# Transformer layer with retention, latent attention, cross-attention and routed experts

A Trainium2 kernel in Tile, and a series of changes to it. Each change is traced through the code, then its result is given.

The kernel runs one layer in phases: input projections and rotary tables, four retention heads, latent causal attention, output projection, cross-attention, routing and 32 experts with an overflow loop. Most phases work through eight blocks of 128 tokens, and many intermediate results pass between phases through DRAM tiles. Most large projections split both operands into a high and a low F32R part and add three TensorE products in PSUM, while ScalarE and VectorE copy results out and do the elementwise work. SBUF pools are nested, so a later pool takes the space of one that has closed, and every tag has a fixed number of slots. The framework orders engines through tile dependencies: a slot goes to its next tile only when all accessors of the earlier one are done.

## The inputs

The reference program's inputs, by name, type and shape:

~~~text
x: float32 [1, 1024, 1024]
mem: float32 [1, 256, 1024]
positions: int32 [1, 1024]
attn_norm_g: float32 [1, 1024]
w_in: float32 [1, 1024, 2496]
mla_q_norm_g: float32 [1, 256]
mla_w_uq: float32 [1, 256, 768]
mla_kv_norm_g: float32 [1, 128]
mla_w_ukv: float32 [1, 128, 1024]
mla_q_qk_g: float32 [1, 192]
mla_k_qk_g: float32 [1, 192]
ret_gn_g: float32 [1, 512]
w_out: float32 [1, 1024, 1024]
cross_norm_g: float32 [1, 1024]
mem_norm_g: float32 [1, 1024]
cross_w_q: float32 [1, 1024, 1024]
cross_w_kv: float32 [1, 1024, 2048]
cross_q_qk_g: float32 [1, 256]
cross_k_qk_g: float32 [1, 256]
cross_w_o: float32 [1, 1024, 1024]
moe_norm_g: float32 [1, 1024]
router_w_group: float32 [1, 1024, 4]
router_b_group: float32 [1, 4]
router_w_expert: float32 [1, 1024, 32]
router_b_expert: float32 [1, 32]
expert_w_gate: float32 [1, 32, 1024, 256]
expert_w_up: float32 [1, 32, 1024, 256]
expert_w_down: float32 [1, 32, 256, 1024]
~~~

## The kernel

This version passes the check below. Parts that the changes do not touch are left out, as marked.

~~~python
import math
from contextlib import ExitStack
import numpy as np
import concourse.bass as bass
import concourse.tile as tile
from concourse import mybir
from concourse._compat import with_exitstack
import concourse._compat as _compat
def _quiet(msg, *args, **kwargs):
    pass
_compat.warn_once_per_call_stack = _quiet
_compat.log.warn_once_per_call_stack = _quiet
try:
    bass.log.warn_once_per_call_stack = _quiet
except Exception:
    pass
F32 = mybir.dt.float32
F32R = mybir.dt.float32r
BF = mybir.dt.bfloat16
I32 = mybir.dt.int32
AF = mybir.ActivationFunctionType
OP = mybir.AluOpType
AX = mybir.AxisListType
PSUM = bass.MemoryType.PSUM
DRAM = bass.MemoryType.DRAM
S = 1024
D = 1024
NT = 8
EPS = 1e-6
NE = 32
FF = 256
CAP = 128
OUT_ROWS = S + 128
NCHUNK = -(-S // CAP)
NH = 4
WB = 4
RAWB = 8
HB = 8
TWO_PI = 2.0 * math.pi
# ... lines 40 to 42 left out
MAGIC = 1.5 * 2 ** 23
PI_IN = 3.1415925
def shape_constants():
# ... lines 46 to 52 left out
    j = np.arange(128)
    c["tri"] = (j[:, None] <= j[None, :]).astype(np.float32)
    c["neg"] = np.where(j[None, :] <= j[:, None], 0.0, -1e30).astype(np.float32)
    c["dec"] = np.stack([dn, up], 1).astype(np.float32).reshape(NT, 128, 2 * NH).transpose(1, 0, 2).copy()
# ... lines 57 to 62 left out
    f = np.float32(10000.0) ** (-np.arange(half, dtype=np.float32) / np.float32(half))
    c["freq"] = np.broadcast_to(f.astype(np.float32), (128, half)).copy()
    return c
_CONSTS = shape_constants()
_CONST_NAMES = ["ident", "tri", "neg", "dec", "freq", "tok", "slot", "pick"]
class Layer:
    def __init__(self, tc, a, out, dbg=None, stop=None):
        self.tc, self.nc, self.a, self.out, self.dbg, self.stop = tc, tc.nc, a, out, dbg or {}, stop
    def slot(self, shape, dtype=F32, name="t", bufs=2):
        return self.P.tile(shape, dtype, name=name, tag=name, bufs=bufs)
    def small(self, shape, name, dtype=F32, bufs=2):
        return self.sm.tile(shape, dtype, name=name, tag=name, bufs=bufs)
    def bank(self, role, n=512):
        t = self.ps.tile([128, 512], F32, name="ps_" + role, tag=role, bufs=self.banks[role])
        return t[:, :n]
    def psum(self, **banks):
        assert sum(banks.values()) <= 8
        self.banks = banks
        return self.tc.tile_pool(name="ps_" + "_".join(banks), bufs=1, space=PSUM, reuse_waits="tile")
    def mm3(self, out, sH, sL, mH, mL, start, stop):
        mm = self.nc.tensor.matmul
        mm(out, sH, mH, start=start, stop=False)
        mm(out, sH, mL, start=False, stop=False)
        mm(out, sL, mH, start=False, stop=stop)
    def split(self, H, L, src, scale=None):
        nc = self.nc
        if scale is None:
            nc.scalar.activation(H, src, AF.Copy)
            nc.vector.tensor_tensor(L, src, H.bitcast(F32), OP.subtract)
        else:
            nc.scalar.activation(H, src, AF.Copy, scale=scale)
            nc.vector.scalar_tensor_tensor(L, src, scale, H.bitcast(F32), OP.mult, OP.subtract)
    def transposes(self, dst, src, n):
        for i in range(n):
            self.nc.tensor.transpose(dst[:, i * 128:(i + 1) * 128], src[:, i * 128:(i + 1) * 128], self.ident)
    def rsqrt(self, out, v):
        sh = list(v.shape)
        e = self.mhalf[:, :1].to_broadcast(sh) if len(sh) == 2 else self.mhalf[:, :1, None].to_broadcast(sh)
        self.nc.gpsimd.tensor_tensor(out, v, e, OP.pow)
    def wpiece(self, srcs, n, gains, name):
        raw = self.wtile().rearrange("p (k n) -> p k n", k=2)
        H = self.W.tile([128, 2, 512], F32R, name="wh", tag="wh", bufs=WB)
        L = self.W.tile([128, 2, 512], F32R, name="wl", tag="wl", bufs=WB)
# ... lines 106 to 112 left out
        else:
            for i in range(len(srcs)):
                self.split(H[:, i, :n], L[:, i, :n], raw[:, i, :n], gains[i])
        return [(H[:, i, :n], L[:, i, :n]) for i in range(len(srcs))]
    def wchunk(self, w, n, gain, nk=8):
        r = []
        for k in range(0, nk, 2):
            ks = [k, k + 1] if k + 1 < nk else [k]
            r += self.wpiece([w(i) for i in ks], n, None if gain is None else [gain[:, i:i + 1] for i in ks], "w")
        return r
    def project(self, out, xt, w):
        n = len(w)
        for k in range(n):
            self.mm3(out, xt[k][0], xt[k][1], w[k][0], w[k][1], k == 0, k == n - 1)
    def dump(self, name, ap):
        if name in self.dbg:
            self.nc.sync.dma_start(self.dbg[name], ap)
    def constants(self):
        nc, a, sm = self.nc, self.a, self.sm
        self.ident = sm.tile([128, 128], F32, name="ident", bufs=1)
        nc.sync.dma_start(self.ident, a["c_ident"])
        self.mhalf = sm.tile([128, 1], F32, name="mhalf", bufs=1)
        nc.gpsimd.memset(self.mhalf, -0.5)
        warm = sm.tile([128, 1], F32, name="warm", bufs=1)
        nc.gpsimd.tensor_tensor(warm, self.mhalf, self.mhalf, OP.mult)
        nc.gpsimd.tensor_tensor(warm, warm, self.mhalf, OP.pow)
        self.gain = {}
        self.load_gain("attn_norm_g", 8)
    def late_constants(self):
        nc, a, sm = self.nc, self.a, self.sm
        self.tri = sm.tile([128, 128], F32, name="tri", bufs=1)
        nc.sync.dma_start(self.tri, a["c_tri"])
        negf = self.slot([128, 128], name="negf", bufs=1)
        nc.sync.dma_start(negf, a["c_neg"])
        self.negb = sm.tile([128, 128], BF, name="negb", bufs=1)
        nc.vector.tensor_copy(self.negb, negf)
        self.identb = sm.tile([128, 128], BF, name="identb", bufs=1)
        nc.vector.tensor_copy(self.identb, self.ident)
        self.dec = sm.tile([128, NT, 2, NH], F32, name="dec", bufs=1)
        nc.sync.dma_start(self.dec.rearrange("p t s h -> p t (s h)"), a["c_dec"])
        for g, n in (("mla_q_norm_g", 2), ("mla_kv_norm_g", 1), ("cross_norm_g", 8), ("mem_norm_g", 8)):
            self.load_gain(g, n)
        self.pos_tables()
    def load_gain(self, name, n):
        t = self.sm.tile([128, n], F32, name=name, bufs=1)
        self.nc.sync.dma_start(t, self.a[name][0].rearrange("(k p) -> p k", p=128))
        self.gain[name] = t
    def pos_tables(self):
        nc, a, sm = self.nc, self.a, self.sm
        pi = sm.tile([128, NT], I32, name="posi", bufs=1)
        nc.sync.dma_start(pi, a["positions"][0].rearrange("(t p) -> p t", p=128))
        pf = sm.tile([128, NT], F32, name="posf", bufs=1)
        nc.vector.tensor_copy(pf, pi)
        fr = sm.tile([128, 64], F32, name="freq", bufs=1)
        nc.sync.dma_start(fr, a["c_freq"])
        ang = self.slot([128, NT, 64], name="ang", bufs=1)
        for t in range(NT):
            nc.vector.tensor_scalar(ang[:, t], fr, pf[:, t:t + 1], None, OP.mult)
        self.cos = self.slot([128, NT, 64], name="cos", bufs=1)
        sn = self.slot([128, NT, 64], name="sn", bufs=1)
        for dst, sh in ((self.cos, math.pi / 2), (sn, 0.0)):
            n = self.slot([128, NT, 64], name="n", bufs=1)
            nc.vector.tensor_scalar(n, ang, 1.0 / TWO_PI, MAGIC + sh / TWO_PI if sh == 0.0 else 0.25, OP.mult, OP.add)
            if sh:
                nc.vector.tensor_scalar(n, n, MAGIC, None, OP.add)
            nc.vector.tensor_scalar(n, n, MAGIC, None, OP.subtract)
            red = self.slot([128, NT, 64], name="red", bufs=1)
            fl = lambda x: x.rearrange("p t c -> p (t c)")
            nc.vector.scalar_tensor_tensor(fl(red), fl(n), -C1, fl(ang), OP.mult, OP.add)
            nc.vector.scalar_tensor_tensor(fl(red), fl(n), -C2, fl(red), OP.mult, OP.add)
            nc.vector.scalar_tensor_tensor(fl(red), fl(n), -C3, fl(red), OP.mult, OP.add)
            nc.vector.tensor_scalar(red, red, sh, PI_IN, OP.add, OP.min)
            nc.vector.tensor_scalar(red, red, -PI_IN, None, OP.max)
            nc.scalar.activation(dst, red, AF.Sin)
        ms = self.slot([128, NT, 64], name="ms", bufs=1)
        nc.vector.tensor_scalar(ms, sn, -1.0, None, OP.mult)
        self.sin = [ms, sn]
        self.mla_tables()
    def mla_tables(self):
# ... lines 192 to 194 left out
        for name in ("mla_q_qk_g", "mla_k_qk_g"):
# ... lines 196 to 199 left out
            nc.sync.dma_start(gn, g[0:128][:, None])
            gg.append(gn)
            C = self.tab.tile([128, NT, 2, 32], F32, name="C" + name, bufs=1)
            Sn = self.tab.tile([128, NT, 2, 32], F32, name="S" + name, bufs=1)
# ... lines 204 to 208 left out
        self.ggn = sm.tile([128, 1], F32, name="ggn", bufs=1)
        nc.vector.tensor_tensor(self.ggn, gg[0], gg[1], OP.mult)
    def split_T(self, src, m, name, bufs):
        H = self.slot([128, 512], F32R, name + "H", bufs)
        L = self.slot([128, 512], F32R, name + "L", bufs)
        self.split(H[:, :m * 128], L[:, :m * 128], src)
        return [(H[:, i * 128:(i + 1) * 128], L[:, i * 128:(i + 1) * 128]) for i in range(m)]
    def to_T(self, src, nblk, name, bufs, role="tr"):
        xt = []
        for b in range(0, nblk, 4):
            m = min(4, nblk - b)
            tr = self.bank(role)
            self.transposes(tr, src[:, b * 128:(b + m) * 128], m)
            xt += self.split_T(tr[:, :m * 128], m, name, bufs)
        return xt
    def to_T1(self, src, m, name, bufs, vector=False, role="tr"):
        tr = self.bank(role)
        self.transposes(tr, src, m)
        t = self.slot([128, 512], F32, name, bufs)
        if vector:
            self.nc.vector.tensor_copy(t[:, :m * 128], tr[:, :m * 128])
        else:
            self.nc.scalar.activation(t[:, :m * 128], tr[:, :m * 128], AF.Copy)
        return [t[:, i * 128:(i + 1) * 128] for i in range(m)]
    def square(self, acc, src, scale=1.0):
        n = 1
        for k in src.shape[1:]:
            n *= k
        junk = self.sm.tile([128, 512], BF, name="junk", tag="junk", bufs=1)
        j = junk[:, :n]
        self.nc.scalar.activation(j, src, AF.Square, accum_out=acc, scale=scale)
    def inv_rms(self, out, ss, n, tag):
        v = self.small(list(ss.shape), "v_" + tag)
        self.nc.vector.tensor_scalar(v, ss, 1.0 / n, EPS, OP.mult, OP.add)
        self.rsqrt(out, v)
    def wtile(self, name="raw"):
        return self.W.tile([128, 1024], F32, name=name, tag="raw", bufs=3)
    def phase_a(self):
        nc, a, sm = self.nc, self.a, self.sm
        x = a["x"][0]
        self.ss1 = sm.tile([128, NT], F32, name="ss1", bufs=1)
        self.ssx = sm.tile([128, NT, 2], F32, name="ssx", bufs=1)
        self.r1 = sm.tile([128, NT], F32, name="r1", bufs=1)
# ... lines 252 to 254 left out
        for tb in range(NT):
            xt = self.wtile("xin")
            nc.sync.dma_start(xt, x[tb * 128:(tb + 1) * 128, :])
            for i in range(2):
                self.square(self.ssx[:, tb, i:i + 1], xt[:, i * 512:(i + 1) * 512])
            self.xT.append(self.to_T(xt, 8, "xT", 2 * NT))
            if tb == 0:
                wc = self.wchunk(lambda k: w_in[k * 128:(k + 1) * 128, 0:448], 448, self.gain["attn_norm_g"])
# ... lines 263 to 268 left out
        self.css = sm.tile([128, NT, 4], F32, name="css", bufs=1)
        for tb in range(NT):
            p = self.bank("pj", 448)
            self.project(p, self.xT[tb], wc)
            c = self.slot([128, 448], name="c", bufs=3)
# ... lines 274 to 279 left out
    def phase_b(self):
        nc, a, sm = self.nc, self.a, self.sm
        w_in = a["w_in"][0]
        r2 = sm.tile([128, NT], F32, name="r2", bufs=1)
        nc.vector.tensor_tensor(r2, self.r1, self.r1, OP.mult)
        vs = sm.tile([128, NT, NH], F32, name="vs", bufs=1)
        nc.vector.tensor_tensor(vs, self.dec[:, :, 0, :], r2[:, :, None].to_broadcast([128, NT, NH]), OP.mult)
        os = sm.tile([128, NT, NH], F32, name="os", bufs=1)
        nc.vector.tensor_tensor(os, self.dec[:, :, 1, :], self.r1[:, :, None].to_broadcast([128, NT, NH]), OP.mult)
        rh = sm.tile([128, NT], F32, name="rh", bufs=1)
        nc.vector.tensor_scalar(rh, self.r1, 0.5, None, OP.mult)
        for h in range(NH):
# ... lines 292 to 298 left out
            for tb in range(NT):
                p = self.bank("pj")
                self.project(p, self.xT[tb], wc)
                tg = self.small([128, 128], "tg")
                nc.scalar.activation(tg, p[:, 384:512], AF.Tanh, scale=rh[:, tb:tb + 1])
                nc.vector.scalar_tensor_tensor(sg[tb // 4][:, tb % 4], tg, 1.0, p[:, 384:512], OP.add, OP.mult)
                wk = self.slot([128, 512], name="wk", bufs=3)
                w2 = self.slot([128, 512], name="w2", bufs=3)
                v = w2[:, 256:384]
                nc.scalar.activation(v, p[:, 256:384], AF.Copy, scale=vs[:, tb, h:h + 1])
                y = p[:, :256].rearrange("p (q s c) -> p q s c", q=2, s=2)
                t1 = wk[:, :256].rearrange("p (q s c) -> p q s c", q=2, s=2)
                nc.vector.tensor_tensor(t1, y, self.cos[:, tb, None, None, :].to_broadcast([128, 2, 2, 64]), OP.mult)
                qk = wk[:, 256:].rearrange("p (q s c) -> p q s c", q=2, s=2)
                for s in range(2):
                    nc.vector.tensor_tensor(qk[:, :, s], y[:, :, 1 - s],
                                            self.sin[s][:, tb, None, :].to_broadcast([128, 2, 64]), OP.mult)
                qkf = wk[:, 256:]
                nc.vector.tensor_tensor(qkf, qkf, wk[:, :256], OP.add)
                tr = self.bank("tr")
                self.transposes(tr, qkf, 2)
                qkT = w2[:, :256]
                nc.scalar.activation(qkT, tr[:, :256], AF.Copy)
                sc = self.bank("sc")
                nc.tensor.matmul(sc[:, :128], qkT[:, 128:], qkT[:, :128], start=True, stop=True)
                sT = w2[:, 384:]
                nc.vector.tensor_tensor(sT, sc[:, :128], self.tri, OP.mult)
                o = sc[:, 128:256]
                if tb:
                    nc.tensor.matmul(o, qkT[:, :128], ssb, start=True, stop=False)
# ... lines 329 to 344 left out
            for tb in range(NT):
# ... lines 346 to 348 left out
                if tb % 4 == 3:
                    rows = slice((tb - 3) * 128, (tb + 1) * 128)
                    for dst in [self.mrd] + ([self.dbg["mixr"]] if "mixr" in self.dbg else []):
                        nc.sync.dma_start(dst[rows, h * 128:(h + 1) * 128].rearrange("(t p) c -> p t c", p=128),
                                          mixr[tb // 4])
    def rope_mla(self, out, y, tb, name, heads):
        nc = self.nc
        C, Sn = self.rt[name]
        t1 = self.small([128, heads, 2, 32], "rt%d" % heads)
        nc.vector.tensor_tensor(t1, y, C[:, tb, None].to_broadcast([128, heads, 2, 32]), OP.mult)
        for s in range(2):
            nc.vector.tensor_tensor(out[:, :, s], y[:, :, 1 - s], Sn[:, tb, s, None, :].to_broadcast([128, heads, 32]),
                                    OP.mult)
        nc.vector.tensor_tensor(out, out, t1, OP.add)
    def phase_c(self):
# ... lines 364 to 366 left out
        wuq = [self.wpiece([wq[k * 128:(k + 1) * 128, i * 384:(i + 1) * 384] for k in range(2)], 384,
                           [gq[:, 0:1], gq[:, 1:2]], "uq") for i in range(2)]
        wukv = self.wpiece([wkv[:, i * 512:(i + 1) * 512] for i in range(2)], 512, [gkv, gkv], "ukv")
        cs = sm.tile([128, NT, 2], F32, name="cs", bufs=1)
        for i, n in enumerate((256, 128)):
            self.inv_rms(cs[:, :, i], self.css[:, :, i], n, "cs")
        KN = [self.slot([128, NH, S], F32R, "KN%d" % i, 1) for i in range(2)]
        KR = [self.slot([128, 2, S], F32R, "KR%d" % i, 1) for i in range(2)]
        V = []
        def prepare(tb):
            tk = slice(tb * 128, (tb + 1) * 128)
            c = self.slot([128, 448], name="c", bufs=3)
            nc.sync.dma_start(c, self.cd[tk, :])
            nc.vector.tensor_scalar(c[:, :256], c[:, :256], cs[:, tb, 0:1], None, OP.mult)
            nc.vector.tensor_scalar(c[:, 256:384], c[:, 256:384], cs[:, tb, 1:2], None, OP.mult)
            cT = self.to_T(c, 3, "cT", 2, "trp")
            st = self.small([128, 8], "st8")
            kn = self.slot([128, NH, 128], name="kn")
            vn = self.slot([128, NH, 128], F32, "vn", NT)
            for i in range(2):
                p = self.bank("pj")
                self.mm3(p, cT[2][0], cT[2][1], wukv[i][0], wukv[i][1], True, True)
                p = p.rearrange("p (h s c) -> p h s c", h=2, s=2)
                for h in range(2):
                    self.square(st[:, 4 + 2 * i + h:5 + 2 * i + h], p[:, h, 0])
                nc.scalar.activation(vn[:, 2 * i:2 * i + 2], p[:, :, 1], AF.Copy)
                nc.scalar.activation(kn[:, 2 * i:2 * i + 2], p[:, :, 0], AF.Copy)
            V.append(vn)
            nc.vector.tensor_tensor(st[:, 4:8], st[:, 4:8], self.css[:, tb, 2:3].to_broadcast([128, 4]), OP.add)
            qT = []
            for i in range(2):
                p = self.bank("pj", 384)
                self.project(p, cT[:2], wuq[i])
                p = p.rearrange("p (h c) -> p h c", h=2)
                for h in range(2):
                    self.square(st[:, 2 * i + h:2 * i + h + 1], p[:, h])
                q = self.slot([128, 3, 128], name="qn")
                nc.scalar.activation(q[:, :2], p[:, :, :128], AF.Copy)
                self.rope_mla(q[:, 2].rearrange("p (h s c) -> p h s c", h=2, s=2),
                              p[:, :, 128:].rearrange("p h (s c) -> p h s c", s=2), tb, "mla_q_qk_g", 2)
                tr = self.bank("trp")
                self.transposes(tr, q.rearrange("p k c -> p (k c)"), 3)
                H = self.slot([128, 3, 128], F32R, name="qTH", bufs=4)
                L = self.slot([128, 3, 128], F32R, name="qTL", bufs=4)
                self.split(H, L, tr[:, :384].rearrange("p (k c) -> p k c", k=3))
                qT.append((H, L))
            f = self.small([128, 8], "f8")
            self.inv_rms(f, st, 192, "f8")
            fq = self.small([128, 4], "fq")
            nc.vector.tensor_scalar(fq, f[:, :4], 192 ** -0.5, None, OP.mult)
            for h in range(NH):
                nc.vector.tensor_scalar(kn[:, h], kn[:, h], f[:, 4 + h:5 + h], None, OP.mult)
            krt = self.slot([128, 512], name="krt")
            kr1 = krt[:, 256:320].rearrange("p (h s c) -> p h s c", h=1, s=2)
            self.rope_mla(kr1, c[:, None, 384:448].rearrange("p h (s c) -> p h s c", s=2), tb, "mla_k_qk_g", 1)
            kr = krt[:, :256].rearrange("p (h c) -> p h c", h=NH)
            nc.vector.tensor_tensor(kr, kr1.rearrange("p h s c -> p h (s c)").to_broadcast([128, NH, 64]),
                                    f[:, 4:8, None].to_broadcast([128, NH, 64]), OP.mult)
            tr = self.bank("trp")
            self.transposes(tr, kn.rearrange("p k c -> p (k c)"), 4)
            self.split(KN[0][:, :, tk], KN[1][:, :, tk], tr.rearrange("p (k c) -> p k c", k=4), self.ggn)
            tr = self.bank("trp")
            self.transposes(tr, kr.rearrange("p k c -> p (k c)"), 2)
            self.split(KR[0][:, :, tk], KR[1][:, :, tk], tr[:, :256].rearrange("p (k c) -> p k c", k=2))
            return qT, fq
        def attend(tb, qT, fq):
            tk = slice(tb * 128, (tb + 1) * 128)
            nk = tb + 1
            groups = {5: [(0, 384), (384, 640)]}.get(nk) or [(k, min(k + 512, nk * 128)) for k in range(0, nk * 128, 512)]
            ng = len(groups)
            po = self.bank("po")
            for h in range(NH):
                i, hh = divmod(h, 2)
                qH, qL = qT[i]
                rows = slice(64 * hh, 64 * hh + 64)
                mx = self.small([128, 4], "mx")
                sc = []
                for g, (k0, k1) in enumerate(groups):
                    s = self.bank("sc")
                    sn = s[:, :k1 - k0]
                    self.mm3(sn, qH[:, hh], qL[:, hh], KN[0][:, h, k0:k1], KN[1][:, h, k0:k1], True, False)
                    self.mm3(sn, qH[rows, 2], qL[rows, 2], KR[0][rows, i, k0:k1], KR[1][rows, i, k0:k1], False,
                             g < ng - 1)
                    if g == ng - 1:
                        nc.tensor.matmul(s[:, k1 - k0 - 128:k1 - k0], self.identb, self.negb, start=False, stop=True)
                    nc.vector.tensor_reduce(mx[:, g:g + 1], sn, axis=AX.X, op=OP.max)
                    sc.append((sn, k0, k1))
                if ng == 2:
                    nc.vector.tensor_tensor(mx[:, 0:1], mx[:, 0:1], mx[:, 1:2], OP.max)
                nb = self.small([128, 1], "nb")
                nc.vector.scalar_tensor_tensor(nb, mx[:, 0:1], -1.0, fq[:, h:h + 1], OP.mult, OP.mult)
                su = self.small([128, 2], "su")
                P = []
                for g, (sn, k0, k1) in enumerate(sc):
                    pt = self.slot([128, 512], name="P", bufs=6)
                    nc.scalar.activation(pt[:, :k1 - k0], sn, AF.Exp, bias=nb, scale=fq[:, h:h + 1],
                                         accum_out=su[:, g:g + 1])
                    P.append(pt)
                if ng == 2:
                    nc.vector.tensor_tensor(su[:, 0:1], su[:, 0:1], su[:, 1:2], OP.add)
                rc = self.small([128, 1], "rc")
                nc.vector.reciprocal(rc, su[:, 0:1])
                PT = []
                for g, (sn, k0, k1) in enumerate(sc):
                    n = k1 - k0
                    nc.vector.tensor_scalar(P[g][:, :n], P[g][:, :n], rc, None, OP.mult)
                    PT += self.to_T1(P[g], n // 128, "PT", 6)
                for kb in range(nk):
                    nc.tensor.matmul(po[:, h * 128:(h + 1) * 128], V[kb][:, h], PT[kb], start=(kb == 0),
                                     stop=(kb == nk - 1))
            oa = self.slot([128, NH, 128], name="oa")
            nc.scalar.activation(oa, po.rearrange("p (h c) -> p h c", h=NH), AF.Copy)
            for dst in [self.mad] + ([self.dbg["mixa"]] if "mixa" in self.dbg else []):
                nc.sync.dma_start(dst.rearrange("(h v) t -> v h t", h=NH)[:, :, tk], oa)
        pre = [prepare(0)]
        for tb in range(NT):
            if tb + 1 < NT:
                pre.append(prepare(tb + 1))
            attend(tb, *pre[tb])
    def phase_d(self):
        nc, a, sm = self.nc, self.a, self.sm
        x = a["x"][0]
        go = sm.tile([128, 8], F32, name="go", bufs=1)
        nc.vector.memset(go[:, :4], 1.0)
        nc.sync.dma_start(go[:, 4:8], a["ret_gn_g"][0].rearrange("(k p) -> p k", p=128))
        self.sx1 = sm.tile([128, NT, 2], F32, name="sx1", bufs=1)
        w = a["w_out"][0]
        oT = [None] * NT
        self.x1T = [[] for _ in range(NT)]
        for c in range(2):
            cols = slice(c * 512, (c + 1) * 512)
            wc = self.wchunk(lambda k: w[k * 128:(k + 1) * 128, cols], 512, go)
            for tb in range(NT):
                rows = slice(tb * 128, (tb + 1) * 128)
                if c == 0:
                    ma = self.slot([128, NH, 128], name="ma")
                    nc.sync.dma_start(ma, self.mad.rearrange("(h v) t -> v h t", h=NH)[:, :, rows])
                    mr = self.slot([128, 512], name="mr")
                    nc.sync.dma_start(mr, self.mrd[rows, :])
                    oT[tb] = self.split_T(ma.rearrange("p h c -> p (h c)"), 4, "oT", 2 * NT)
                    oT[tb] += self.to_T(mr, 4, "oT", 2 * NT)
                xr = self.slot([128, 512], name="xr", bufs=4)
                nc.sync.dma_start(xr, x[rows, cols])
                p = self.bank("pj")
                self.project(p, oT[tb], wc)
                nc.vector.tensor_tensor(xr, p, xr, OP.add)
                nc.sync.dma_start(self.x1d[rows, cols], xr)
                self.square(self.sx1[:, tb, c:c + 1], xr)
                P, self.P = self.P, self.X
                self.x1T[tb] += self.to_T(xr, 4, "x1T", 2 * NT)
                self.P = P
                if "x1" in self.dbg:
                    nc.sync.dma_start(self.dbg["x1"][rows, cols], xr)
        self.rx1 = sm.tile([128, NT], F32, name="rx1", bufs=1)
        t = self.small([128, NT], "t8")
        nc.vector.tensor_tensor(t, self.sx1[:, :, 0], self.sx1[:, :, 1], OP.add)
        self.inv_rms(self.rx1, t, D, "rx1")
    def phase_e0(self):
        nc, a, sm = self.nc, self.a, self.sm
        gg = []
        for name in ("cross_q_qk_g", "cross_k_qk_g"):
            g = self.small([128, 2], "g_" + name, bufs=1)
            nc.sync.dma_start(g, a[name][0].rearrange("(k p) -> p k", p=128))
            gg.append(g)
        ggc = sm.tile([128, 2], F32, name="ggc", bufs=1)
        nc.vector.tensor_tensor(ggc, gg[0], gg[1], OP.mult)
        mT = []
        for m in range(2):
# ... lines 535 to 541 left out
            nc.vector.tensor_scalar(mt, mt, sq[:, 3:4], None, OP.mult)
            mT.append(self.to_T(mt, 8, "mT", 4))
        w = a["cross_w_kv"][0]
        self.cK = [[self.slot([128, 2, 256], F32R, "cK", 8) for _ in range(2)] for _ in range(NH)]
        self.cV = [[None, None] for _ in range(2)]
        for c in range(4):
            wc = self.wchunk(lambda k: w[k * 128:(k + 1) * 128, c * 512:(c + 1) * 512], 512, self.gain["mem_norm_g"])
            for m in range(2):
                p = self.bank("pj")
                self.project(p, mT[m], wc)
                if c >= 2:
# ... lines 553 to 566 left out
                for i in range(4):
                    h, d = 2 * c + i // 2, i % 2
                    ms = slice(m * 128, (m + 1) * 128)
                    self.split(self.cK[h][0][:, d, ms], self.cK[h][1][:, d, ms], tr[:, i * 128:(i + 1) * 128],
                               ggc[:, d:d + 1])
    def phase_e(self):
        nc, a, sm = self.nc, self.a, self.sm
        w = a["cross_w_q"][0]
        for c in range(2):
            wc = self.wchunk(lambda k: w[k * 128:(k + 1) * 128, c * 512:(c + 1) * 512], 512, self.gain["cross_norm_g"])
            for tb in range(NT):
                r = self.rx1[:, tb:tb + 1]
                p = self.bank("pj")
                self.project(p, self.x1T[tb], wc)
                q = self.slot([128, 512], name="cq")
# ... lines 582 to 587 left out
                nc.vector.tensor_scalar(f, f, 1.0 / 16, None, OP.mult)
                qT = self.to_T(q, 4, "qT", 2)
                s = self.bank("sc")
                for h in range(2):
                    K = self.cK[2 * c + h]
                    for d in range(2):
                        self.mm3(s[:, h * 256:(h + 1) * 256], qT[2 * h + d][0], qT[2 * h + d][1], K[0][:, d], K[1][:, d],
                                 d == 0, d == 1)
                mx = self.small([128, 2], "cmx")
# ... lines 597 to 600 left out
                P = self.slot([128, 512], name="cP")
                for h in range(2):
                    hs = slice(h * 256, (h + 1) * 256)
                    nc.scalar.activation(P[:, hs], s[:, hs], AF.Exp, bias=nb[:, h:h + 1], scale=f[:, h:h + 1],
                                         accum_out=su[:, h:h + 1])
                rc = self.small([128, 2], "crc")
                nc.vector.reciprocal(rc, su)
                for h in range(2):
                    hs = slice(h * 256, (h + 1) * 256)
                    nc.vector.tensor_scalar(P[:, hs], P[:, hs], rc[:, h:h + 1], None, OP.mult)
                PT = self.to_T1(P, 4, "PT", 2, True, "trb")
# ... lines 612 to 623 left out
    def phase_f(self):
# ... lines 625 to 627 left out
        wr = sm.tile([128, 8, 36], F32, name="wr", bufs=1)
        nc.sync.dma_start(wr[:, :, :4], a["router_w_group"][0].rearrange("(p k) n -> p k n", k=8))
        nc.sync.dma_start(wr[:, :, 4:], a["router_w_expert"][0].rearrange("(p k) n -> p k n", k=8))
        self.logits = sm.tile([128, NT, 36], F32, name="logits", bufs=1)
# ... lines 632 to 634 left out
        s2 = sm.tile([128, NT, 3], F32, name="s2", bufs=1)
        r2 = sm.tile([128, NT], F32, name="rx2", bufs=1)
# ... lines 637 to 681 left out
    def route(self):
        nc, a, M = self.nc, self.a, self.M
        t = lambda n, name: M.tile([128, NT, n], F32, name=name, tag="g_" + name, bufs=1)
        bc = lambda ap, n: ap[:, None, :].to_broadcast([128, NT, n])
        col = lambda ap, n: ap.to_broadcast([128, NT, n])
        V = nc.vector
        bias = M.tile([128, 36], F32, name="rbias", bufs=1)
        nc.sync.dma_start(bias[:, :4], a["router_b_group"][0].partition_broadcast(128))
        nc.sync.dma_start(bias[:, 4:], a["router_b_expert"][0].partition_broadcast(128))
        pick = M.tile([128, 12], F32, name="pick", bufs=1)
        nc.sync.dma_start(pick, a["c_pick"])
        tok = M.tile([128, NT], F32, name="tok", bufs=1)
        nc.sync.dma_start(tok, a["c_tok"])
        slot = M.tile([128, 129], F32, name="slot", bufs=1)
# ... lines 696 to 699 left out
        def first_max(oh, z, n, pk, work):
            V.tensor_reduce(one[:, :, 0], z, axis=AX.X, op=OP.max)
            V.tensor_tensor(work, z, col(one, n), OP.is_equal)
            V.tensor_tensor(work, work, bc(pk, n), OP.mult)
            V.tensor_reduce(one[:, :, 0], work, axis=AX.X, op=OP.max)
            V.tensor_tensor(oh, work, col(one, n), OP.is_equal)
# ... lines 706 to 715 left out
        w32 = M.tile([128, NT, 8, 4], F32, name="w32", bufs=1)
# ... lines 717 to 745 left out
        B = [M.tile([128, NT, 3, NE], F32, name="B%d" % i, bufs=1) for i in range(2)]
# ... lines 747 to 755 left out
        ind = M.tile([128, NT, NE], BF, name="ind", bufs=1)
        V.tensor_tensor(ind, B[0][:, :, 2], B[1][:, :, 2], OP.add)
        trib = M.tile([128, 128], BF, name="trib", bufs=1)
        V.tensor_tensor(trib, self.tri, self.ident, OP.subtract)
        ones = M.tile([128, 128], BF, name="ones", bufs=1)
# ... lines 761 to 769 left out
        cnt = M.tile([128, 1], F32, name="cnt", bufs=1)
        V.tensor_reduce(cnt, pc[:, :NE], axis=AX.X, op=OP.max)
        nch = M.tile([128, 1], I32, name="nch", bufs=1)
# ... lines 773 to 776 left out
        place = [M.tile([128, NT], F32, name="place%d" % i, bufs=1) for i in range(2)]
# ... lines 778 to 783 left out
        if "idx" in self.dbg:
            f = M.tile([128, NE], F32, name="idxf", bufs=1)
            V.tensor_copy(f, self.idx)
            nc.sync.dma_start(self.dbg["idx"], f)
    def lists(self):
        nc, M = self.nc, self.M
        pl = self.bank("py", 3 * NE)
        for t in range(NT):
            for i in range(2):
                A = M.tile([128, 128], F32, name="A", tag="A", bufs=3)
# ... lines 794 to 796 left out
        gate = M.tile([128, NE], F32, name="gate", tag="gate", bufs=2)
        nc.vector.tensor_copy(gate, pl[:, NE:2 * NE])
        ix = M.tile([128, NE], F32, name="ixf", tag="ixf", bufs=2)
        nc.vector.tensor_scalar(ix, pl[:, 2 * NE:], -1.0, 1.0, OP.mult, OP.add)
        idx = M.tile([128, NE], I32, name="idx", tag="idx", bufs=2)
        nc.vector.scalar_tensor_tensor(idx, ix, self.slotcol, pl[:, :NE], OP.mult, OP.add)
        return idx, gate
    def overflow(self):
# ... lines 805 to 807 left out
        with tc.For_i(1, n):
# ... lines 809 to 813 left out
            with tc.For_i(0, NE) as e:
                ic = M.tile([128, 1], I32, name="ic", bufs=1)
                nc.sync.dma_start(ic, self.ixd[:, bass.ds(e, 1)])
                gc = M.tile([128, 1], F32, name="gc", bufs=1)
# ... lines 818 to 822 left out
                raw = [M.tile([128, 8 * FF], F32, name="raw", tag="raw", bufs=RAWB) for _ in range(3)]
# ... lines 824 to 826 left out
                xT = M.tile([128, D], F32, name="xT", tag="y", bufs=2)
# ... lines 828 to 839 left out
                aT = M.tile([128, FF], F32, name="sl", tag="sl", bufs=2)
                nc.vector.tensor_copy(aT, tr[:, :FF])
                y = M.tile([128, D], F32, name="y", tag="y", bufs=2)
# ... lines 843 to 850 left out
    def expert_act(self, p, gate):
        nc, M = self.nc, self.M
        sl = M.tile([128, FF], F32, name="sl", tag="sl", bufs=2)
        nc.scalar.activation(sl, p[:, :FF], AF.Silu)
        act = M.tile([128, 2, 128], F32, name="act", tag="act", bufs=2)
        pj = lambda ap: ap.rearrange("t (p j) -> t j p", j=2)
        nc.vector.scalar_tensor_tensor(act, pj(sl), gate, pj(p[:, FF:]), OP.mult, OP.mult)
        return act.rearrange("t j p -> t (j p)")
    def moe(self):
        nc, a, M = self.nc, self.a, self.M
        wg, wu, wd = a["expert_w_gate"][0], a["expert_w_up"][0], a["expert_w_down"][0]
        z = M.tile([128, D], F32, name="zero", tag="y", bufs=2)
        nc.vector.memset(z, 0.0)
        nc.sync.dma_start(self.out[S:OUT_ROWS, :], z)
        NX = 3
        xb = self.xb = [M.tile([128, D], F32, name="xg%d" % i, bufs=1) for i in range(NX)]
        for i in range(NX):
            nc.gpsimd.memset(xb[i], 0.0)
        for e in range(NE):
# ... lines 870 to 873 left out
            raw = [M.tile([128, 8 * FF], F32, name="raw", tag="raw", bufs=RAWB) for _ in range(3)]
# ... lines 875 to 877 left out
            W = []
            for j in range(4):
                H = M.tile([128, 2, 2, FF], F32R, name="H", tag="H", bufs=HB)
                L = M.tile([128, 2, 2, FF], F32R, name="L", tag="L", bufs=HB)
# ... lines 882 to 886 left out
            for j in range(2):
                H = M.tile([128, D], F32R, name="H", tag="H", bufs=HB)
                L = M.tile([128, D], F32R, name="L", tag="L", bufs=HB)
                self.split(H, L, raw[2][:, j * D:(j + 1) * D])
                Wd.append((H, L))
            xT = []
            for b in range(2):
                tr = self.bank("tr")
                self.transposes(tr, xg[:, b * 512:(b + 1) * 512], 4)
                H = M.tile([128, 512], F32R, name="xH", tag="xH", bufs=4)
                L = M.tile([128, 512], F32R, name="xL", tag="xL", bufs=4)
# ... lines 898 to 904 left out
            aH = M.tile([128, FF], F32R, name="aH", tag="aH", bufs=2)
            aL = M.tile([128, FF], F32R, name="aL", tag="aL", bufs=2)
            self.split(aH, aL, tr[:, :FF])
            y = M.tile([128, D], F32, name="y", tag="y", bufs=2)
            for i in range(2):
                cs = slice(i * 512, (i + 1) * 512)
                py = self.bank("py")
                self.project(py, [(aH[:, j * 128:(j + 1) * 128], aL[:, j * 128:(j + 1) * 128]) for j in range(2)],
# ... lines 913 to 917 left out
    def run(self):
        tc = self.tc
        with ExitStack() as es:
            E = es.enter_context
            self.sm = E(tc.tile_pool(name="sm", bufs=1))
            dr = E(tc.tile_pool(name="dr", bufs=1, space=DRAM))
            self.x1d = dr.tile([S, D], F32, name="x1d")
            self.hmd = dr.tile([S, D], F32, name="hmd")
            self.cd = dr.tile([S, 448], F32, name="cd")
            self.mrd = dr.tile([S, 512], F32, name="mrd")
            self.mad = dr.tile([512, S], F32, name="mad")
            self.ocd = dr.tile([D, S], F32, name="ocd")
            self.ixd = dr.tile([128, NE], I32, name="ixd")
            self.gtd = dr.tile([128, NE], F32, name="gtd")
            pool = lambda name: tc.tile_pool(name=name, bufs=1, reuse_waits="tile")
            with pool("W") as self.W:
                with pool("tab") as self.tab:
                    with pool("A") as self.P, self.psum(pj=3, tr=2, sc=2, st=1) as self.ps:
                        self.constants()
                        self.phase_a()
                        self.phase_b()
                    if self.stop == "b":
                        return
                    with pool("C") as self.P, self.psum(pj=1, trp=1, sc=3, tr=2, po=1) as self.ps:
                        self.phase_c()
                if self.stop == "c":
                    return
                with pool("X") as self.X:
                    with pool("D") as self.P, self.psum(pj=4, tr=4) as self.ps:
                        self.phase_d()
                    if self.stop == "d":
                        return
                    with pool("E") as self.P, self.psum(pj=2, tr=2, sc=2, trb=1, po=1) as self.ps:
                        self.phase_e0()
                        self.phase_e()
                if self.stop == "e":
                    return
                with pool("F") as self.P, self.psum(pj=4, tr=3, pl=1) as self.ps:
                    self.phase_f()
                if self.stop == "f":
                    return
            with pool("M") as self.M, self.psum(ab=2, py=3, tr=3) as self.ps:
                self.route()
                self.moe()
                self.overflow()
@with_exitstack
def kernel_body(ctx, tc, a, out):
    Layer(tc, a, out).run()
_INS = ['x', 'mem', 'positions', 'attn_norm_g', 'w_in', 'mla_q_norm_g', 'mla_w_uq', 'mla_kv_norm_g', 'mla_w_ukv',
# ... lines 967 to 969 left out
def kernel(**inputs):
    import concourse.bacc as _bacc
    from concourse.bass_utils import run_bass_kernel_spmd as _run
    nc = _bacc.Bacc("TRN2", target_bir_lowering=False, num_devices=1)
    arrays, aps = {}, {}
    for name in _INS + ["c_" + n for n in _CONST_NAMES]:
# ... lines 976 to 979 left out
        aps[name] = nc.dram_tensor(f"in_{name}_dram", a.shape, mybir.dt.from_np(a.dtype), kind="ExternalInput").ap()
    out = nc.dram_tensor("out_0_dram", (OUT_ROWS, D), F32, kind="ExternalOutput").ap()
    with tile.TileContext(nc) as tc:
        kernel_body(tc, aps, out)
    r = _run(nc, [arrays], core_ids=[0])
    return r.results[0]["out_0_dram"][:S].reshape(1, S, D)
~~~

## The check

Each version is built for the chip and then run in the instruction-level simulator with its race detector on. The run must end, and the outputs must be finite and agree with the reference within bounds. A version can fail by a data race (a PSUM bank conflict among them), a semaphore race, a deadlock, NaN or inf, wrong values, a read of memory that it has not written, or a refusal by the build. The simulator fills memory that was never written with NaN and refuses most reads of bytes that still belong to an earlier tile. Tile gives a tile its slot at its first write; tiles of one tag take their slots in the order in which the code first writes them, while other ready work may be reordered; a deadlock over slots is found when the kernel is built.

## Change 1, to the kernel above

~~~diff
--- before.py
+++ after.py
@@ -140,7 +140,7 @@
         self.load_gain("attn_norm_g", 8)
     def late_constants(self):
         nc, a, sm = self.nc, self.a, self.sm
-        self.tri = sm.tile([128, 128], F32, name="tri", bufs=1)
+        self.tri = self.slot([128, 128], F32, "tri", 1)
         nc.sync.dma_start(self.tri, a["c_tri"])
         negf = self.slot([128, 128], name="negf", bufs=1)
         nc.sync.dma_start(negf, a["c_neg"])
@@ -163,9 +163,9 @@
         nc.sync.dma_start(pi, a["positions"][0].rearrange("(t p) -> p t", p=128))
         pf = sm.tile([128, NT], F32, name="posf", bufs=1)
         nc.vector.tensor_copy(pf, pi)
-        fr = sm.tile([128, 64], F32, name="freq", bufs=1)
+        fr = self.slot([128, 64], F32, "freq", 1)
         nc.sync.dma_start(fr, a["c_freq"])
-        ang = self.slot([128, NT, 64], name="ang", bufs=1)
+        ang = self.slot([128, NT, 64], name="wk", bufs=3)
         for t in range(NT):
             nc.vector.tensor_scalar(ang[:, t], fr, pf[:, t:t + 1], None, OP.mult)
         self.cos = self.slot([128, NT, 64], name="cos", bufs=1)
~~~

The change moves `tri` and the `freq` tile from the `sm` pool to pool `A`, and gives `ang` the tag `wk` with three slots. Two things are to be checked: whether every read of `self.tri` comes before pool `A` closes, and whether `ang` keeps its slot through its last read in `pos_tables` while `phase_b` takes `wk` tiles.

`phase_b` reads `tri` in `nc.vector.tensor_tensor(sT, sc[:, :128], self.tri, OP.mult)`, inside pool `A`. `route` reads it again in `V.tensor_tensor(trib, self.tri, self.ident, OP.subtract)`, inside pool `M`, after `A`, `tab` and `W` have closed. The bytes of `tri` therefore stay owned until `route`.

`ang` fills 2 KB, like any `wk` tile. Its last read is the second pass's `-C1` line, which needs no `phase_b` tile, so its slot comes free.

The circle runs through `tri`. Pool `C` opens where `A` stood, so a `C` tile over those bytes waits for `route`. A stall in `attend` also stops `prepare`, because `qTH` has 4 slots at 2 per block. The two `wuq` pieces and the `wukv` piece thus keep three of four `wh` slots. The first `phase_d` piece takes the fourth, and the second waits. Pieces two to four hold all three `raw` slots, so the next column's first piece waits too. `M` is laid over the space of `W`, `tab` and `C`, so `trib` is never written and `tri` never released.

Verdict: it deadlocks.

Result: the version deadlocked.

~~~text
DeadlockException: Deadlock detected!
Tile wh_4825 (needed by I-4829, InstActivation from kernel.py::93) is waiting for a slot of tag 'wh' (without tag= or offset=, a tile's tag is its name) of pool 'W' (bufs=4); all of that tag's slots are held by wh_2578, wh_2587, wh_2596, wh_4816.
Tile raw_5307 (needed by I-5310, InstDMACopy from kernel.py::110) is waiting for a slot of tag 'raw' (without tag= or offset=, a tile's tag is its name) of pool 'W' (bufs=3); all of that tag's slots are held by raw_4824, raw_4833, raw_4842.
If the tiles on a line above must be live at the same time, raise bufs= for their tag or give some of them another tag.
  line 982, in kernel: with tile.TileContext(nc) as tc:
~~~

## Change 2, to the kernel above

~~~diff
--- before.py
+++ after.py
@@ -373,7 +373,7 @@
         KN = [self.slot([128, NH, S], F32R, "KN%d" % i, 1) for i in range(2)]
         KR = [self.slot([128, 2, S], F32R, "KR%d" % i, 1) for i in range(2)]
         V = []
-        def prepare(tb):
+        for tb in range(NT):
             tk = slice(tb * 128, (tb + 1) * 128)
             c = self.slot([128, 448], name="c", bufs=3)
             nc.sync.dma_start(c, self.cd[tk, :])
@@ -428,9 +428,6 @@
             tr = self.bank("trp")
             self.transposes(tr, kr.rearrange("p k c -> p (k c)"), 2)
             self.split(KR[0][:, :, tk], KR[1][:, :, tk], tr[:, :256].rearrange("p (k c) -> p k c", k=2))
-            return qT, fq
-        def attend(tb, qT, fq):
-            tk = slice(tb * 128, (tb + 1) * 128)
             nk = tb + 1
             groups = {5: [(0, 384), (384, 640)]}.get(nk) or [(k, min(k + 512, nk * 128)) for k in range(0, nk * 128, 512)]
             ng = len(groups)
@@ -478,11 +475,6 @@
             nc.scalar.activation(oa, po.rearrange("p (h c) -> p h c", h=NH), AF.Copy)
             for dst in [self.mad] + ([self.dbg["mixa"]] if "mixa" in self.dbg else []):
                 nc.sync.dma_start(dst.rearrange("(h v) t -> v h t", h=NH)[:, :, tk], oa)
-        pre = [prepare(0)]
-        for tb in range(NT):
-            if tb + 1 < NT:
-                pre.append(prepare(tb + 1))
-            attend(tb, *pre[tb])
     def phase_d(self):
         nc, a, sm = self.nc, self.a, self.sm
         x = a["x"][0]
@@ -938,7 +930,7 @@
                         self.phase_b()
                     if self.stop == "b":
                         return
-                    with pool("C") as self.P, self.psum(pj=1, trp=1, sc=3, tr=2, po=1) as self.ps:
+                    with pool("C") as self.P, self.psum(pj=2, trp=1, sc=3, tr=1, po=1) as self.ps:
                         self.phase_c()
                 if self.stop == "c":
                     return
~~~

The change merges `prepare` and `attend` into one loop body per `tb`, without the one-block lookahead, and moves one PSUM bank from `tr` to `pj`. Two things are to be checked: whether each `tr` tile is copied out by `to_T1` before the next one needs the only bank, and whether `qT`, `fq`, `tk` and `cs` hold the current block's values throughout the merged body.

`to_T1` takes one `tr` bank, transposes at most four 128-column blocks into it, and copies them to a `PT` tile with one ScalarE activation. It returns slices of `PT` only, so nothing reads the bank after the copy. A head makes one or two such calls, since `ng` is at most 2. The copy needs one of six `PT` slots. Those are freed by the `po` matmuls of earlier heads, which read `V` and `PT` and use no `tr` bank. One bank therefore serves the calls in turn, and the total is 2+1+3+1+1 = 8 banks.

`tk` is set at the top of the body and not assigned again, so the `KN` columns and the `mad` columns agree. `qT = []` and `fq` are made afresh in each block before the head loop reads them. `cs` is written before the loop and no name in the body replaces it. Scores read `KN` and `KR` up to column `nk * 128`, with `nk = tb + 1`, which this block and the earlier ones have written. Each block's values hold throughout.

Verdict: it passes the check.

Result: the version passed the check.

## Change 3, on top of change 2

~~~diff
--- before.py
+++ after.py
@@ -930,7 +930,7 @@
                         self.phase_b()
                     if self.stop == "b":
                         return
-                    with pool("C") as self.P, self.psum(pj=2, trp=1, sc=3, tr=1, po=1) as self.ps:
+                    with pool("C") as self.P, self.psum(pj=1, trp=1, sc=3, tr=2, po=1) as self.ps:
                         self.phase_c()
                 if self.stop == "c":
                     return
~~~

The change returns one PSUM bank in the merged `phase_c` loop from `pj` to `tr`, leaving one `pj` and two `tr`. Two things are to be checked: whether every reader of `p`, including `square` and `rope_mla`, can finish before the next `pj` tile is first written, and whether no reader of `p` waits on work that itself needs a later `pj` tile.

In the key and value loop, `p` is read by two `square` calls and by the copies to `vn` and `kn`. In the query loop it is read by two `square` calls, the copy to `q`, and the three products of `rope_mla`; the closing add reads only `out` and `t1`. All these readers write SBUF: `st`, `junk`, `vn`, `kn`, `q`, `t1`. `vn` has 8 slots for 8 blocks. The scaling by `f`, which needs the squares of later `pj` tiles, acts on the copy in `kn`, so the bank does not wait for it.

`kn` and `qn` have two slots each, so a new tile waits for the transposes of the tile two before it. Those need the `trp` bank, which the splits into `cTH`, `cTL`, `KN`, `KR`, `qTH` and `qTL` free. `cTH` and `cTL` have two slots each, freed by the `pj` matmuls of two blocks earlier. `qTH` has 4 slots at two per block, so a split waits for score matmuls two blocks earlier. Those matmuls use `sc`, never `pj`. None of these waits leads to a later `pj` tile, so one bank passes along in order, within 1+1+3+2+1 = 8.

Verdict: it passes the check.

Result: the version passed the check.
